# A change to a kernel

A Trainium2 kernel in Tile. Each change is traced through the code before it is run; then its result is given, and at the end why.

## The inputs

From the reference program:

~~~python
D_MODEL = 2048
BATCH = 1
SEQ = 128
DEPTH = 2
DEC_BATCH = 1
DEC_SEQ = 128
PAST_LEN = 128
GRID_W = 64
HEAD_DIM = 128
MLA_HEADS = D_MODEL // (2 * HEAD_DIM)
MLA_Q_LORA = 3 * D_MODEL // 8
MLA_KV_LORA = D_MODEL // 4
MLA_NOPE_DIM = 128
MLA_ROPE_DIM = 64
MLA_V_DIM = 128
GQA_HEADS = D_MODEL // (2 * HEAD_DIM)
GQA_KV_HEADS = 2
DIFF_HEADS = D_MODEL // (2 * HEAD_DIM)
D_FF = ((8 * D_MODEL // 3 + 255) // 256) * 256
CONV_W = 3
ROPE_BASE = 10000.0
EPS = 1e-6
Q_BLOCK = 128
N_EVEN = (DEPTH + 1) // 2
N_ODD = DEPTH // 2
N_IN_AB = MLA_Q_LORA + MLA_KV_LORA + MLA_ROPE_DIM + (GQA_HEADS + 2 * GQA_KV_HEADS) * HEAD_DIM
N_IN_C = DIFF_HEADS * (2 * HEAD_DIM + 2 * HEAD_DIM + 2 * HEAD_DIM)
MLA_SCALE = (MLA_NOPE_DIM + MLA_ROPE_DIM) ** -0.5
HEAD_SCALE = HEAD_DIM ** -0.5
kernel_name = "hybrid_mla_gqa_diffattn_convffn_prefix_dit_step"
~~~

The reference program's inputs, by name, type and shape:

~~~text
x_prompt: float32 [1, 128, 2048]
x_sample: float32 [1, 128, 2048]
cache_mla_ckv: float32 [1, 1, 128, 512]
cache_mla_krope: float32 [1, 1, 128, 64]
cache_gqa_k: float32 [1, 1, 128, 2, 128]
cache_gqa_v: float32 [1, 1, 128, 2, 128]
cache_diff_k: float32 [1, 1, 128, 8, 2, 128]
cache_diff_v: float32 [1, 1, 128, 8, 256]
c: float32 [1, 2048]
c_ctx: float32 [2048]
w_ada: float32 [2, 2048, 12288]
b_ada: float32 [2, 12288]
g_norm_mix: float32 [2, 2048]
g_norm_ffn: float32 [2, 2048]
w_in_ab: float32 [1, 2048, 2880]
g_mla_q: float32 [1, 768]
w_mla_q_up: float32 [1, 768, 1536]
g_mla_kv: float32 [1, 512]
w_mla_kv_up: float32 [1, 512, 2048]
g_gqa_q: float32 [1, 128]
g_gqa_k: float32 [1, 128]
w_out_ab: float32 [1, 2048, 2048]
w_in_c: float32 [1, 2048, 6144]
lambda_q1: float32 [1, 128]
lambda_k1: float32 [1, 128]
lambda_q2: float32 [1, 128]
lambda_k2: float32 [1, 128]
g_diff_sub: float32 [1, 256]
w_out_c: float32 [1, 2048, 2048]
w_ffn_up: float32 [2, 2048, 11264]
w_ffn_conv: float32 [2, 3, 11264]
b_ffn_conv: float32 [2, 11264]
w_ffn_down: float32 [2, 5632, 2048]
g_final: float32 [2048]
~~~

## The kernel

This version passes the check below. Parts that the changes do not touch are left out, as marked.

~~~python
# ... lines 1 to 5 stand in the diff
from concourse import mybir
from concourse._compat import with_exitstack
F32 = mybir.dt.float32
F32R = mybir.dt.float32r
BF16 = mybir.dt.bfloat16
AF = mybir.ActivationFunctionType
ALU = mybir.AluOpType
AX = mybir.AxisListType
PSUM = bass.MemoryType.PSUM
P = 128
D = 2048
KD = D // P
T = 128
# ... lines 19 to 21 left out
NL = 2
# ... lines 23 to 27 left out
NFF = D_FF // P
# ... lines 29 to 32 left out
_FIELDS = [
    ("ident", 128), ("ones", 128), ("inv", 5), ("mhalf", 16),
# ... lines 35 to 40 left out
_AT = {}
# ... lines 42 to 54 left out
LAST_LATE = ([(c, k) for c in range(3) for k in range(8)] + [(c, k) for c in range(3) for k in range(8, 14)]
# ... lines 56 to 63 left out
FEATS += [(1, j, q) for j in (1, 0) for q in range(4)]
FEATS += [(1, 2, 0)]
FEATS += [(1, j, q) for j in (4, 3) for q in range(4)]
FEATS += [(1, 5, 1), (1, 5, 2), (1, 5, 3)]
# ... lines 68 to 77 stand in the diff
    small = ctx.enter_context(tc.tile_pool(name="small", bufs=4))
    pacc = ctx.enter_context(tc.tile_pool(name="pacc", bufs=3, space=PSUM))
# ... lines 80 to 93 stand in the diff
    def C(name):
        a, w = _AT[name]
        return cst[:, a:a + w]
    ident, ones = C("ident"), C("ones")
# ... lines 98 to 102 left out
    scl = T_(keep, [P, NL, 2, KD, 2], "scl")
    condw = T_(keep, [P, KD, 32], "condw")
    pool.memset(condw, 0.0)
    act.activation(condw[:, :, 0:2], C("cond").rearrange("p (k r) -> p k r", r=2), AF.Silu)
# ... lines 107 to 113 stand in the diff
            if next(g, chains) is chains:
                chains.remove(g)
    def start(g):
        if next(g, chains) is not chains:
            chains.append(g)
    def flush():
        while chains:
# ... lines 121 to 123 left out
    def stat_add(st, src, n):
# ... lines 125 to 133 left out
        else:
            pool.tensor_tensor(out=st["acc"], in0=st["acc"], in1=sq, op=ALU.add)
    def rstd(cols, n):
        v = T_(small, [P, 2], "rv")
        at = 0
        for ps in cols:
            w = n // len(cols)
            dve.tensor_scalar(out=v[:, at:at + w], in0=ps, scalar1=EPS, scalar2=None, op0=ALU.add)
            at += w
# ... lines 143 to 147 left out
    def att_bank():
        return T_(ppool["att"], [P, 512], "att", bufs=3)
    def stat_rstd(st, width, bank=bank):
        ps = bank()
# ... lines 152 to 156 left out
    def diagonal(r, cols):
        dg = T_(tmp, [P, 2 * T], "diag", bufs=1)
        for i, c in enumerate(cols):
# ... lines 160 to 162 left out
    def spread(dg, cols=(0, 1), bank=bank):
        ps = bank()
        n = len(cols) * T
        pe.matmul(ps[:, :n], ones, dg[:, :n], start=True, stop=True)
        return ps[:, :n]
    def split(out_hi, out_lo, src, pin=lambda i: i):
        pin(act.copy(out_hi, src))
        pin(dve.tensor_tensor(out=out_lo, in0=src, in1=out_hi.bitcast(F32), op=ALU.subtract))
    fine = [False]
    class Weights:
        def __init__(self, src, nblk, per_tile, cycle=0):
            self.src, self.nblk, self.per = src, nblk, per_tile
            self.cycle = cycle
            self.at, self.blocks = 0, []
            self.half = None
        def load(self):
            raw = T_(wpool, [P, 4, 512], "raw").rearrange("p g n -> p (g n)")
            sp.dma_start(out=raw, in_=self.src[self.at])
            self.at += 1
            return raw
        def ahead(self, pin):
            if not self.half:
                self.half = [self.load(), 0]
            raw, lo = self.half
            self.blocks += self.halves(raw, lo, pin)
            self.half = None if lo else [raw, 8]
        def halves(self, raw, lo, pin=lambda i: i):
            wh = T_(wpool, [P, 1024], "wh", F32R, bufs=4)
            wl = T_(wpool, [P, 1024], "wl", F32R, bufs=4)
            split(wh, wl, raw[:, lo * P:(lo + 8) * P], pin)
            return [(wh[:, b * P:(b + 1) * P], wl[:, b * P:(b + 1) * P]) for b in range(8)]
        def chunk(self):
            while len(self.blocks) < self.nblk:
# ... lines 196 to 199 left out
                if self.cycle:
                    n = min(n, self.cycle - self.at * n % (-(-self.cycle // n) * n))
                n *= self.nblk if self.per < TB else 1
                raw = T_(wpool, [P, 4, 512], "raw").rearrange("p g n -> p (g n)")
                sp.dma_start(out=raw[:, :n * P], in_=self.src[self.at, :, :n * P])
                self.at += 1
                n0 = FINE if fine[0] else 8
                for lo in range(0, n, n0):
                    hi = min(lo + n0, n)
                    w = (hi - lo) * P
                    if lo % 8 == 0:
                        wh_ = T_(wpool, [P, 1024], "wh", F32R, bufs=4)
                        wl_ = T_(wpool, [P, 1024], "wl", F32R, bufs=4)
                    at = lo % 8 * P
                    wh, wl = wh_[:, at:at + w], wl_[:, at:at + w]
                    split(wh, wl, raw[:, lo * P:hi * P])
                    for b in range(hi - lo):
                        s = slice(b * P, (b + 1) * P)
                        self.blocks.append((wh[:, s], wl[:, s]))
# ... lines 219 to 225 stand in the diff
        count = [0] * 3
        for n, (c, k) in enumerate(order):
            if mid and n == len(order) // 2:
                mid()
# ... lines 230 to 232 left out
            a, b = count[c] == 0, count[c] == KD - 1
            count[c] += 1
            pin(pe.matmul(ps[c][:, :NT], wh, xh(k), start=a, stop=False))
            pin(pe.matmul(ps[c][:, :NT], wh, xl(k), start=False, stop=False))
# ... lines 237 to 243 stand in the diff
            k = (i + first) % (last + 1)
            wh, wl = blocks[k]
            fixed(pe.matmul(ps[:, :n], wh, xh(k), start=(i == 0), stop=False))
            fixed(pe.matmul(ps[:, :n], wh, xl(k), start=False, stop=False))
            if between and i == (last + 1) // 2:
                between()
            fixed(pe.matmul(ps[:, :n], wl, xh(k), start=False, stop=(i == last)))
        return ps[:, :n]
    ada = {"i": 2, "t": 0, "due": 0.0}
    feat = {"i": 0, "unit": None, "due": 0.0}
    stage = ["ab"]
    pinned = [False]
    done = set()
    later = []
    def row_tile(l, j, q, t, odd="draw"):
        src = A["w_ada"][l, j, q, t]
        if t % 2 == 0 or odd != "draw":
            raw = T_(wpool, [P, 4, 512], "raw") if odd == "raw" and t % 2 else T_(wpool, [P, 4, 512], "araw", bufs=1)
            sp.dma_start(out=raw, in_=src)
            return [raw[:, g] for g in range(4)]
        out = []
        for h in range(2):
            raw = T_(wpool, [P, 2, 512], "draw", bufs=2)
            sp.dma_start(out=raw, in_=src[:, 2 * h:2 * h + 2])
            out += [raw[:, g] for g in range(2)]
        return out
    def load_half(j, h, raws):
        out = []
        for t in (0, 1):
            if raws:
                raw = T_(wpool, [P, 4, 512], "raw")
                sp.dma_start(out=raw, in_=A["w_ada"][0, j, 0, 2 * h + t])
# ... lines 276 to 280 left out
    def half_unit(j, h, raws, pin=lambda i: i):
        ps = T_(ppool["ada"], [P, 512], "ada", bufs=1)
        for k in range(KD):
            g = k % 4
            pin(pe.matmul(ps[32 * g:32 * g + 32, :NT], condw[:, k, :], raws[k],
                          start=(k < 4), stop=(k >= KD - 4), skip_group_check=True))
        am = T_(tmp, [P, 512], "am", bufs=1)
        act.copy(am[:, :NT], ps[:, :NT])
        pt = T_(ppool["ada"], [P, 512], "ada", bufs=1)
        for b in range(2):
            pe.transpose(pt[:, b * P:(b + 1) * P], am[:, b * P:(b + 1) * P], ident)
        at = slice(2 * h, 2 * h + 2)
        out = mod[:, 0, j, at]
        dve.tensor_reduce(out=out, in_=pt[:, :NT].rearrange("p (b g r) -> p b r g", b=2, g=4)[:, :, 0:2],
                          axis=AX.X, op=ALU.add)
        dve.tensor_tensor(out=out, in0=out, in1=vector("bada", 0, j, 0)[:, at], op=ALU.add)
        if j == 1:
            dve.scalar_tensor_tensor(out=scl[:, 0, 0, at], in0=out, scalar=1.0,
                                     in1=vector("gmix", 0, 0, 0)[:, at], op0=ALU.add, op1=ALU.mult)
        if h == 1:
            done.add((0, j, 0))
    def vector(name, l, j, q):
        at = (l * _AT[name][1] // NL) + j * KD + 4 * q
        return C(name)[:, at:at + 4, None].to_broadcast([P, 4, 2])
    def ada_finish(l, j, q):
        got = dict(ada)
# ... lines 307 to 310 left out
        def turn(pin=None):
            pt = bank() if pin else T_(ppool["ada"], [P, 512], "ada", bufs=1)
            pin = pin or (lambda i: i)
            for b in range(4):
                pin(pe.transpose(pt[:, b * P:(b + 1) * P], got["am"][:, b * P:(b + 1) * P], ident))
            out = mod[:, l, j, 4 * q:4 * q + 4]
            dve.tensor_reduce(out=out, in_=pt.rearrange("p (b g r) -> p b r g", b=4, g=4)[:, :, 0:2],
                              axis=AX.X, op=ALU.add)
            biased(l, j, q)
        return [copy, turn]
    def biased(l, j, q):
        out = mod[:, l, j, 4 * q:4 * q + 4]
        dve.tensor_tensor(out=out, in0=out, in1=vector("bada", l, j, q), op=ALU.add)
        scales(l, j, q, out)
    def scales(l, j, q, out):
        if j in (1, 4):
            dve.scalar_tensor_tensor(out=scl[:, l, j // 4, 4 * q:4 * q + 4], in0=out, scalar=1.0,
                                     in1=vector("gmix" if j == 1 else "gffn", l, 0, q),
# ... lines 329 to 337 stand in the diff
            out = mod[:, l, j, 4 * q + t]
            halves = [(0, 4)] if whole and t % 2 == 0 else [(0, 2), (2, 2)]
            part = T_(small, [P, 2], "part") if len(halves) > 1 else None
            for g, n in halves:
                raw = T_(wpool, [P, 4, 512], "araw", bufs=1) if n == 4 else T_(wpool, [P, 2, 512], "draw", bufs=2)
                sp.dma_start(out=raw, in_=A["w_ada"][l, j, q, t][:, g:g + n])
                for c in range(2):
                    if whole:
# ... lines 346 to 352 stand in the diff
                        accum_out=out[:, c:c + 1] if g + n == 4 else part[:, c:c + 1]))
                    if (t, g + n, c) == (3, 4, 1):
                        scales(l, j, q, mod[:, l, j, 4 * q:4 * q + 4])
                    yield n / 4
    def feature_step():
        if feat["unit"] is None:
            feat["unit"] = feature_unit(*FEATS[feat["i"]], stage[0][:3] == "ffn")
        cost = next(feat["unit"])
        if FEATS[feat["i"]] in done:
            feat["i"] += 1
            feat["unit"] = None
        return cost
    def sum_rows(t, raw, ps=None):
        if t == 0:
            ada["ps"] = ps or T_(ppool["ada"], [P, 512], "ada", bufs=1)
        for g in range(4):
# ... lines 369 to 375 stand in the diff
        if ada["i"] >= until:
            return
        l, j, q = ROWS[ada["i"]]
        t, g = divmod(ada["t"], 4)
        if g == 0:
            ada["raw"] = row_tile(l, j, q, t, "raw" if ada["i"] < 4 else "draw" if ada["i"] < 8 else "araw")
        if g == 3:
            sum_rows(t, ada["raw"])
        ada["t"] += 1
        if ada["t"] == 16:
            later.extend(ada_finish(l, j, q))
            ada["i"] += 1
            ada["t"] = 0
    def pump(rows, feats=0.0, until=None):
        until = until or RLIMIT[stage[0]]
        step()
        ada["due"] += rows
        while ada["due"] >= 0.25:
            if ada["i"] >= until and not later:
                ada["due"] = 0.0
                break
            ada["due"] -= 0.25
            row_step(until)
        feat["due"] += feats
        while feat["due"] >= 0.5 and feat["i"] < FLIMIT[stage[0]]:
            feat["due"] -= feature_step()
    def ensure(l, j, qs=range(4)):
        for u in [(l, j, q) for q in qs]:
            while u in ROWS and ada["i"] <= ROWS.index(u):
                row_step()
            while u in FEATS and u not in done:
                feature_step()
            while u not in done:
                later.pop(0)()
# ... lines 410 to 416 stand in the diff
            pin(eng.tensor_tensor(out=hx[:, c, NT:2 * NT], in0=h, in1=hx[:, c, :NT].bitcast(F32),
                                  op=ALU.subtract))
        for c in chunks:
            h = T_(tmp, [P, NT], "nt", bufs=4)
            pin(dve.tensor_tensor(out=h, in0=x[:, c], in1=rb, op=ALU.mult))
            for g in range(2):
# ... lines 423 to 425 left out
                if g == 0:
                    pin(dve.tensor_scalar(out=h[:, s], in0=h[:, s], scalar1=a_, scalar2=b_,
                                          op0=ALU.mult, op1=ALU.add))
                else:
                    pin(act.activation(h[:, s], h[:, s], AF.Identity, scale=a_, bias=b_))
            pin(act.copy(hx[:, c, :NT], h))
            lows.append((c, h))
            if not fixed or len(lows) > 1:
                low(*lows.pop(0))
        for c, h in lows:
            low(c, h)
    def modulated(st, l, which, W, fixed):
        ensure(l, 3 * which + 1)
        ensure(l, 3 * which)
        while later:
            later.pop(0)()
        u = ROWS[ada["i"]]
# ... lines 443 to 450 left out
        modulate(hx, rb, l, which, range(KD), fixed)
        ada["i"] += 1
        rest = ada_finish(*u)
        def last_rows():
# ... lines 455 to 461 stand in the diff
            W.ahead(lambda i: i)
        return hx, ps, [last_rows, turn]
    def residual(ps, l, which, c, st=None):
        for g in range(2):
            s = slice(g * T, (g + 1) * T)
            dve.scalar_tensor_tensor(out=x[:, c, s], in0=ps[:, s],
                                     scalar=mod[:, l, 3 * which + 2, c, g:g + 1],
                                     in1=x[:, c, s], op0=ALU.mult, op1=ALU.add)
        if st is not None:
            stat_add(st, x[:, c], KD)
    def rope(dst, src, heads, half, cn, sn):
# ... lines 473 to 475 left out
        for a in range(0, P, 2 * half):
            lo, hi = slice(a, a + half), slice(a + half, a + 2 * half)
            for to, of in ((hi, lo), (lo, hi)):
# ... lines 479 to 481 left out
        dve.tensor_tensor(out=dst, in0=dst, in1=t[:, :heads], op=ALU.add)
    def softmax_parts(s, mx, sums, rs, const, p):
# ... lines 484 to 486 left out
        if rs is None:
# ... lines 488 to 491 left out
        for g, c in ((0, slice(0, T)), (1, slice(T, 3 * T))):
            act.activation(p[:, c], s[:, c], AF.Exp, bias=nmx[:, g:g + 1],
                           scale=const if rs is None else rs[:, g:g + 1],
                           accum_out=sums[:, g:g + 1])
    def transposed(pl, p):
        pt = T_(ppool["att"], [P, 512], "att", bufs=3)
        for b in range(3):
            pe.transpose(pt[:, b * T:(b + 1) * T], p[:, b * T:(b + 1) * T], ident)
        o = T_(pl, [P, 3 * T], "pT", bufs=2)
        act.copy(o, pt[:, :3 * T])
        return o
    def head_ab(pl, pairs, rs, v, hx, c):
        s = T_(ppool["att"], [P, 512], "att", bufs=3)
        for g, ks in ((0, slice(0, T)), (1, slice(T, 3 * T))):
            for i, (q, k) in enumerate(pairs):
# ... lines 507 to 510 left out
        p = T_(pl, [P, 3 * T], "p", bufs=2)
# ... lines 512 to 516 left out
        yield
        pT = transposed(pl, p)
        yield
        o = T_(ppool["att"], [P, 512], "att", bufs=3)
        pe.matmul(o[:, 0:T], v(0), pT[:, 0:T], start=True, stop=True)
        pe.matmul(o[:, T:NT], v(1), pT[:, T:2 * T], start=True, stop=False)
        pe.matmul(o[:, T:NT], v(2), pT[:, 2 * T:], start=False, stop=True)
# ... lines 524 to 531 stand in the diff
                kr = T_(ab, [P, 3 * T], "kr")
# ... lines 533 to 543 stand in the diff
                rsm = T_(ab, [P, 2], "rsmla")
                pr = T_(pj, [P, 15, NT], "proj")
                ck, kb, vb = pr[:, 6:10], pr[:, 11:13], pr[:, 13:15]
                sq, sk = stat_init(), stat_init()
                def queries(c):
# ... lines 549 to 554 left out
                    if c == 5:
                        yield
                        yield
# ... lines 558 to 560 left out
                def latents(c):
                    stat_add(sk, ck[:, c], 4)
                    if c == 3:
                        yield
                        yield
                        r = stat_rstd(sk, 512)
                        yield
                        dg = diagonal(r, (0, 1))
                        yield
                        rb = spread(dg)
                        for i in range(4):
# ... lines 572 to 574 left out
                            for g, to in ((0, slice(0, T)), (1, slice(2 * T, 3 * T))):
                                split(kv_in[:, i, 0, to], kv_in[:, i, 1, to],
                                      ck[:, i, g * T:(g + 1) * T])
                        sp.dma_start(out=A["o_ckv"], in_=ck[:, :, 0:T])
                def key_rope():
                    act.copy(kr[:, 0:T], pr[:, 10, 0:T])
                    sp.dma_start(out=A["o_krope"], in_=kr[0:64, 0:T])
                    rope(kr[:, None, 2 * T:], pr[:, 10:11, T:], 1, 32, "rcm", "rsm")
                    yield
                def keys(c):
                    s2 = T_(tmp, [P, NT], "sq", bufs=2)
                    act.activation(s2, kb[:, c], AF.Square)
                    yield
# ... lines 588 to 592 left out
                    yield
                    dg = diagonal(r, (0, 1))
                    yield
                    dve.scalar_tensor_tensor(out=kb[:, c], in0=kb[:, c], scalar=C("gkn"),
                                             in1=spread(dg), op0=ALU.mult, op1=ALU.mult)
                    act.copy(kg[:, c, 0:T], kb[:, c, 0:T])
# ... lines 599 to 601 left out
                def values(c):
                    pt = T_(ppool["att"], [P, 512], "att", bufs=3)
                    for g in range(2):
                        pe.transpose(pt[:, g * T:(g + 1) * T], vb[:, c, g * T:(g + 1) * T], ident)
                    act.copy(vg[:, 0, c], pt[:, 0:T])
                    act.copy(vg[:, 2, c], pt[:, T:NT])
                    if c == 1:
                        sp.dma_start(out=A["o_gqa_v"], in_=vg[:, 0])
                    yield
                def finish(c):
                    if c < 6:
                        start(queries(c))
                    elif c < 10:
                        start(latents(c - 6))
                    elif c == 10:
                        start(key_rope())
                    elif c < 13:
                        start(keys(c - 11))
                    elif c == 14:
                        start(values(0))
                    elif c == 15:
                        start(values(1))
                def part(W, k0, n, first, rate, between=None, **kw):
                    for c in range(23):
                        ps = gemm(W.chunk(), lambda k: hx[:, k0 + k, :NT], lambda k: hx[:, k0 + k, NT:2 * NT])
                        to = pr[:, c] if c < 15 else qb[:, c - 15]
                        if first:
                            act.copy(to, ps)
                        else:
                            dve.tensor_tensor(out=to, in0=to, in1=ps, op=ALU.add)
                        if between:
                            between(c)
                        pump(rate, **kw)
                second = {}
                def second_half(c):
                    if c == 2:
                        second[1] = load_half(1, 1, False)
                    elif c == 8:
                        half_unit(1, 1, second[1])
                        second[0] = load_half(0, 1, False)
                    elif c == 15:
                        half_unit(0, 1, second[0])
                    elif c > 15:
                        pump(2 * RATE["in"], until=4)
                for h in range(2):
                    modulate(hx, rb0, 0, 0, range(2 * h, 2 * h + 2))
                    W = Weights(A["w_in_ab"][3 * h:3 * h + 3], 2, 8, cycle=23)
# ... lines 649 to 652 left out
                W = Weights(A["w_in_ab"][6:], 4, 4, cycle=23)
                for q in range(1, 4):
# ... lines 655 to 658 left out
                        caches()
                        load_row()
                    modulate(hx, rb0, 0, 0, range(4 * q, 4 * q + 4))
                    if q < 3:
# ... lines 663 to 669 stand in the diff
                WK = Weights(A["w_kv_up"], 4, 4)
                qh, qlo = (lambda k: ql[:, k, :NT]), (lambda k: ql[:, k, NT:])
                kh, klo = (lambda k: kv_in[:, k, 0]), (lambda k: kv_in[:, k, 1])
                qn, qr = {}, None
                def gqa_query(h):
# ... lines 675 to 677 left out
                    yield
# ... lines 679 to 686 left out
                def gqa(h):
                    k = kg[:, h // 4]
                    return head_ab(hp, [(qb[:, h], k)], rsb[:, h], lambda b: vg[:, b, h // 4], o, 8 + h)
                def mla(h, qnh, qrh, knh, vh):
                    half = slice(64 * (h % 2), 64 * (h % 2) + 64)
                    return head_ab(hp, [(qnh, knh), (qrh[half], kr[half])], rsm,
# ... lines 693 to 695 left out
                for h in range(8):
                    if h % 2 == 0:
                        for i in range(2):
                            ps = gemm(WQ.chunk(), qh, qlo)
                            qn[h + i] = T_(hp, [P, NT], "qn", bufs=4)
# ... lines 701 to 705 left out
                        qr = T_(hp, [P, NT], "qr", bufs=2)
# ... lines 707 to 713 left out
                    kn = T_(hp, [P, 3 * T], "kn", bufs=2)
# ... lines 715 to 717 left out
                    vt = T_(hp, [P, 3 * T], "vt", bufs=2)
                    act.copy(vt, ps)
                    pump(RATE["heads"], FRATE["heads"])
                    def values_and_head(h, vt, *a):
                        pt = T_(ppool["att"], [P, 512], "att", bufs=3)
                        for b in range(3):
                            pe.transpose(pt[:, b * T:(b + 1) * T], vt[:, b * T:(b + 1) * T], ident)
                        vm = T_(hp, [P, 3, P], "vm", bufs=2)
                        act.copy(vm.rearrange("p b d -> p (b d)"), pt[:, :3 * T])
                        yield
                        yield from mla(h, *a, vm)
# ... lines 729 to 731 left out
        W = Weights(A["w_out_ab"], KD, 1)
        oh, ol = (lambda k: o[:, k, :NT]), (lambda k: o[:, k, NT:2 * NT])
        for c in range(KD):
            fine[0] = c >= KD - QUIET[1]
            residual(gemm(W.chunk(), oh, ol, first=8), l, 0, c, st)
            quiet = c >= KD - QUIET[1]
            pump(0 if quiet else RATE["out0"], 0 if quiet else FRATE["out0"])
    def mixer_c(cp, hx, W, ready, todo, st):
        l = 1
        lm = T_(cp, [P, 2], "lm")
# ... lines 742 to 748 stand in the diff
        dve.scalar_tensor_tensor(out=nlam, in0=ex[:, 1:2], scalar=-LAMBDA_INIT, in1=ex[:, 0:1],
                                 op0=ALU.add, op1=ALU.subtract)
        xh, xl = (lambda k: hx[:, k, :NT]), (lambda k: hx[:, k, NT:2 * NT])
        product = lambda: ready.pop(0) if ready else gemm(W.chunk(), xh, xl, between=todo.pop(0) if todo else None)
        T_(cp, [P, SHIFT // 4 - 24], "pad")
        o_all = T_(cp, [P, KD, ROW], "oall", F32R)
        def project(h):
            q = T_(cp, [P, 2, NT], "dq", bufs=2)
            k = T_(cp, [P, 2, 3 * T], "dk", bufs=2)
            v = T_(cp, [P, 3, 2 * P], "dv", bufs=2)
            sp.dma_start(out=k[:, :, T:2 * T], in_=A["cache_diff_k"][:, 2 * h:2 * h + 2])
            sp.dma_start(out=v[:, 1], in_=A["cache_diff_v"][:, h])
# ... lines 761 to 763 left out
            for dst, to in ((q, T), (k, 2 * T)):
                for i in range(2):
                    ev = T_(cp, [P, NT], "dev", bufs=2)
# ... lines 767 to 770 left out
            sp.dma_start(out=A["o_diff_k"][:, 2 * h:2 * h + 2], in_=k[:, :, 0:T])
            pt = T_(ppool["att"], [P, 512], "att", bufs=3)
            for i in range(2):
                ev = T_(cp, [P, NT], "dev", bufs=2)
# ... lines 775 to 781 left out
            sp.dma_start(out=A["o_diff_v"][:, h], in_=v[:, 0])
            return q, k, v
        def attend(h, q, k, v):
            mx = T_(small, [P, 2, 2], "dmx")
            sums = T_(small, [P, 2, 2], "dsums")
            pj = []
            for j in range(2):
                s = T_(ppool["att"], [P, 512], "att", bufs=3)
# ... lines 790 to 792 left out
                p = T_(cp, [P, 3 * T], f"p{j}", bufs=1)
                softmax_parts(s, mx[:, j], sums[:, j], None, HEAD_SCALE, p)
                pj.append(p)
# ... lines 796 to 799 left out
            for g, ks in ((0, slice(0, T)), (1, slice(T, 3 * T))):
                dve.tensor_scalar(out=pj[1][:, ks], in0=pj[1][:, ks], scalar1=nl[:, g:g + 1],
                                  scalar2=None, op0=ALU.mult)
                dve.scalar_tensor_tensor(out=pj[0][:, ks], in0=pj[0][:, ks],
                                         scalar=rec[:, 0, g:g + 1], in1=pj[1][:, ks],
                                         op0=ALU.mult, op1=ALU.add)
            yield
            pT = transposed(cp, pj[0])
            yield
            o = T_(ppool["att"], [P, 512], "att", bufs=3)
# ... lines 810 to 813 left out
            on = T_(cp, [P, 2, NT], "on", bufs=1)
# ... lines 815 to 818 left out
            pool.tensor_scalar(out=var, in0=ss, scalar1=1.0 / 256, scalar2=EPS,
                               op0=ALU.mult, op1=ALU.add)
# ... lines 821 to 827 left out
            yield
            pt = T_(ppool["att"], [P, 512], "att", bufs=3)
# ... lines 830 to 834 left out
            split(o_all[:, 2 * h:2 * h + 2, :NT], o_all[:, 2 * h:2 * h + 2, NT:2 * NT], src)
# ... lines 836 to 839 left out
        W = Weights(A["w_out_c"], KD, 1)
        oh, ol = (lambda k: o_all[:, k, :NT]), (lambda k: o_all[:, k, NT:2 * NT])
        ready = first_three(W, oh, ol, LAST_LATE)
        for c in range(KD):
            fine[0] = c >= KD - QUIET[2]
            residual(ready.pop(0) if ready else gemm(W.chunk(), oh, ol), l, 0, c, st)
# ... lines 846 to 849 left out
        while later:
            later.pop(0)()
    def ffn(hx, W, ready, todo, l, st):
        xh, xl = (lambda k: hx[:, k, :NT]), (lambda k: hx[:, k, NT:2 * NT])
# ... lines 854 to 866 stand in the diff
                y3 = y.rearrange("p (g t) -> p g t", g=2)
                p3 = ps.rearrange("p (g t) -> p g t", g=2)
                pin(dve.scalar_tensor_tensor(out=y3[:, :, 1:], in0=p3[:, :, :T - 1],
                                             scalar=cw[:, 0, m:m + 1], in1=y3[:, :, 1:],
                                             op0=ALU.mult, op1=ALU.add))
                pin(dve.scalar_tensor_tensor(out=y3[:, :, :T - 1], in0=p3[:, :, 1:],
                                             scalar=cw[:, 2, m:m + 1], in1=y3[:, :, :T - 1],
                                             op0=ALU.mult, op1=ALU.add))
                if early:
                    W.ahead(pin)
                return y
            def up(q):
                gs = []
                for i in range(q * KQ, (q + 1) * KQ):
# ... lines 881 to 886 left out
                    act.activation(gate, gate, AF.Silu)
                    dve.tensor_tensor(out=val, in0=gate, in1=val, op=ALU.mult)
                    g = T_(fp, [P, ROW], "g", F32R, bufs=KQ)
                    split(g[:, :NT], g[:, NT:2 * NT], val)
                    gs.append(g)
# ... lines 892 to 904 left out
            while feat["i"] < FLIMIT[stage[0]]:
                feature_step()
    with banks("pab") as ppool["ada"]:
        ppool["att"] = ppool["ada"]
        for c in range(0, KD, 4):
# ... lines 910 to 916 stand in the diff
                act.activation(sq[-1], x[:, c:c + 4], AF.Square)
            for a, b in ((0, 1), (2, 3), (0, 2)):
                dve.tensor_tensor(out=sq[a], in0=sq[a], in1=sq[b], op=ALU.add)
# ... lines 920 to 928 stand in the diff
        W = Weights(A["w_up"][0], KD, 1)
        hx, ready, todo = modulated(st, 0, 1, W, False)
    stage[0] = "ffn0"
# ... lines 932 to 938 stand in the diff
        load_cw(1)
        st = stat_init()
        mixer_c(cp, hx, W, ready, todo, st)
        W = Weights(A["w_up"][1], KD, 1)
        hx, ready, todo = modulated(st, 1, 1, W, True)
    stage[0] = "ffn1"
    st = stat_init()
    ffn(hx, W, ready, todo, 1, st)
    rb = norm_scale(st)
    for c in range(KD):
        dve.scalar_tensor_tensor(out=x[:, c], in0=x[:, c], scalar=C("gfin")[:, c:c + 1], in1=rb,
# ... lines 950 to 955 stand in the diff
    col = np.tile(np.arange(GRID_W), n_rows).astype(np.float32)
    n_freq = rot_dim // 4
    freqs = np.float32(10000.0) ** (-np.arange(n_freq, dtype=np.float32) / np.float32(n_freq))
    ang = np.concatenate([row[:, None] * freqs, col[:, None] * freqs], axis=-1).astype(np.float32)
# ... lines 960 to 963 left out
def _feat(v):
    v = v.reshape(*v.shape[:-1], -1, P)
    return np.moveaxis(v, -1, 0)
def _blocks(w, order, per_tile):
    k, m = w.shape
    w = w.reshape(k // P, P, m // P, P)[:, :, order]
    w = w.transpose(2, 1, 0, 3)
    n = len(order)
# ... lines 972 to 976 left out
def _layout(i):
    f = {}
    f["ident"] = np.eye(P, dtype=np.float32)
    f["ones"] = np.ones((P, P), np.float32)
# ... lines 981 to 994 left out
    a["wconv"] = _feat(np.concatenate([i["w_ffn_conv"], i["b_ffn_conv"][:, None]], 1))
    xs = np.stack([i["x_prompt"][0], i["x_sample"][0]])
    a["xT"] = xs.reshape(2, T, KD, P).transpose(3, 2, 0, 1)
    a["cache_ckv"] = i["cache_mla_ckv"][0, 0].reshape(T, 4, P).transpose(2, 1, 0)
    kr = i["cache_mla_krope"][0, 0].T
    a["cache_krope"] = np.concatenate([kr, kr], 0)
    a["cache_gqa_k"] = i["cache_gqa_k"][0, 0].transpose(2, 1, 0)
    a["cache_gqa_v"] = i["cache_gqa_v"][0, 0]
# ... lines 1003 to 1025 left out
    order = [b + 2 * h + j for h in range(8) for b in (0, 16, 32) for j in range(2)]
    a["w_in_c"] = _blocks(i["w_in_c"][0], order, 1)
    a["w_out_c"] = _blocks(i["w_out_c"][0], range(16), 1)
    order = [b + m for m in range(NFF) for b in (0, NFF)]
# ... lines 1030 to 1038 left out
def kernel(**inputs):
# ... lines 1040 to 1043 left out
    A = {}
    for n, a in arrays.items():
        A[n] = nc.dram_tensor(n, a.shape, F32, kind="ExternalInput").ap()
    for n, s in _OUTS.items():
        A[n] = nc.dram_tensor(n, s, F32, kind="ExternalOutput").ap()
# ... lines 1049 to 1061 left out
~~~

## The check

Each version is built for the chip and then run in the instruction-level simulator with its race detector on. The run must end, and the outputs must be finite and agree with the reference within bounds. A version can fail by a data race, a semaphore race, a deadlock, NaN or inf, wrong values, a read of memory that it has not written, or a refusal by the build. The simulator fills memory that was never written with NaN and refuses most reads of bytes that still belong to an earlier tile. Tile gives a tile its slot at its first write; tiles of one tag take their slots in the order in which the code first writes them, while other ready work may be reordered; a deadlock over slots is found when the kernel is built. The race detector takes semaphore waits and drains, with what follows from them, as order. Queue order serves between TensorE's matmuls and transposes, except in the row-tile case below; on another engine it does not order a compute instruction's write after an earlier compute instruction's read, whatever the distance. It also counts as data races, when nothing orders them, two engines on one PSUM bank and 32-partition quadrant, reads included; two matmuls from different row tiles of one tiling mode into one bank and quadrant; and two Pool instructions in which different Q7 cores both read or both write the same 16 partitions, the cores being counted from each operand's start partition. A wait on an engine's compute instruction covers its earlier compute instructions. Most reads of SBUF or PSUM bytes last written under another tensor's name are refused, padding included.

## Change 1, to the kernel above

~~~diff
--- before.py
+++ after.py
@@ -1,5 +1,5 @@
 import math
-from contextlib import ExitStack
+from contextlib import ExitStack, contextmanager
 import numpy as np
 import concourse.bass as bass
 import concourse.tile as tile
@@ -68,10 +68,274 @@
 RLIMIT = {"ab": 14, "ffn0": 15, "c": 18, "ffn1": 19}
 FLIMIT = {"ab": 6, "ffn0": 18, "c": 26, "ffn1": 29}
 INV = {2048: 0, 768: 1, 512: 2, 128: 3, 256: 4}
+ENGINES = ["SP", "PE", "Activation", "DVE", "Pool"]
+HOP = 120.0
+BATCH = 600.0
+PATIENCE = 2500.0
+AHEAD = 450
+REACH = 300
+class Wall:
+    engine = None
+    def __init__(self, pools):
+        self.pools, self.need, self.after, self.est = pools, None, [], 0.0
+def AS_IS(i):
+    return i
+def size(ap):
+    n = 1
+    for s in ap.ap[1:]:
+        n *= s[1]
+    return n
+_masks = {}
+def mask(b):
+    shape = b.tensor.shape
+    row = 1
+    for s in list(shape)[1:]:
+        row *= s
+    key = (row, b.offset, tuple(tuple(s) for s in b.ap))
+    if key in _masks:
+        return _masks[key]
+    cell = max(1, row // 1024)
+    at = b.offset % row
+    starts = [at]
+    dims = [tuple(s) for s in b.ap[1:]]
+    span = 1
+    while dims and dims[-1][0] <= max(span, cell):
+        s, n = dims.pop()
+        span = (n - 1) * s + span
+    for s, n in dims:
+        starts = [a + s * k for a in starts for k in range(n)]
+    m = 0
+    for a in starts:
+        lo, hi = a // cell, (a + span - 1) // cell
+        m |= ((1 << (hi - lo + 1)) - 1) << lo
+    out = m
+    _masks[key] = out
+    return out
+class Op:
+    def __init__(self, n, ins):
+        self.n, self.ins = n, ins
+        self.engine = str(ins.engine).split(".")[-1]
+        self.after = []
+        self.est = 0.0
+        self.main = self.low = self.set = False
+        self.late = 0.0
+        kind = type(ins).__name__
+        aps = [a for a in list(ins.ins) + list(ins.outs) if getattr(a, "bass_ap", None) is not None]
+        w = max(size(a) for a in aps)
+        two = sum(size(a) == w for a in ins.ins if getattr(a, "bass_ap", None) is not None)
+        self.bytes = 0
+        if self.engine == "SP":
+            o = ins.outs[0]
+            self.bytes = 4 * size(o) * o.ap[0][1]
+            self.cost = 330.0
+        elif kind == "InstMatmult":
+            mv = ins.ins[0]
+            n = size(mv)
+            self.main = mv.dtype == F32R
+            self.late = 170.0
+            if self.main:
+                self.cost = n * 0.4427
+            elif ins.outs[0].ap[0][1] == 32:
+                self.cost = 0.43 * n
+            else:
+                self.cost = max((1 if ins.is_transpose else 2) * (n * 0.843 + 1), 110.0)
+        elif self.engine == "DVE":
+            if kind == "InstCustomDveAnt":
+                self.cost, self.late, self.low = 138 + 1.042 * w, 160.0, True
+            elif kind == "InstTensorScalarPtr" and two == 1 and w >= 128 and len(aps) <= 3:
+                self.cost, self.late = 140 + 0.5 * w, 80.0
+            else:
+                self.cost, self.late = 80 + 1.045 * w, 80.0
+        elif self.engine == "Activation":
+            self.cost, self.late = 160 + 0.84 * w, 40.0
+            if kind == "InstActivation":
+                self.cost += 60 + 140 * (len(ins.outs) > 1)
+        else:
+            self.cost = 700.0 if kind == "InstTensorTensor" and w < 8 else 250 + 2.7 * w
+class Order:
+    def __init__(self, tc, nc):
+        self.tc, self.nc = tc, nc
+        self.home, self.turn = {}, {}
+        self.gone, self.wall = {}, {}
+    def tile(self, pl, ap, tag, bufs):
+        name = ap.tensor.name
+        key = (pl.id, tag)
+        line = self.turn.setdefault(key, [])
+        self.home[name] = (key, len(line), bufs or pl._bufs, pl.id, pl.space == PSUM)
+        line.append(name)
+    @contextmanager
+    def pool(self, **kw):
+        space = kw.get("space")
+        with self.tc.tile_pool(**kw) as p:
+            self.wall[p.id] = Wall(self.gone.get(space, ()))
+            yield p
+        self.gone[space] = self.gone.get(space, ()) + (p.id,)
+    def settle(self):
+        block = [i for i in self.nc.cur_bb.bb.instructions if type(i).__name__ != "BassTilePoolBoundary"]
+        ops = [Op(n, i) for n, i in enumerate(block)]
+        self.depend(ops)
+        for line in self.place(ops).values():
+            for a, b in zip(line, line[1:]):
+                self.tie(b, a)
+        for line in self.turn.values():
+            firsts = [self.first[n] for n in line if n in self.first]
+            for a, b in zip(firsts, firsts[1:]):
+                if a.engine != b.engine:
+                    self.tie(b, a)
+    def tie(self, b, a):
+        self.tc.add_manual_dep(b.ins, a.ins.name, mybir.DependencyInfo(
+            mybir.DependencyClass.NoSync, mybir.DependencyReason.DATA), reason="order")
+    def depend(self, ops):
+        wrote, read, users = {}, {}, {}
+        self.first = {}
+        pool_users, walls = {}, []
+        for op in ops:
+            op.uses = []
+            for aps, out in ((op.ins.ins, False), (op.ins.outs, True)):
+                for a in aps:
+                    b = getattr(a, "bass_ap", None)
+                    if b is not None and b.tensor.name in self.home:
+                        op.uses.append((b, out))
+                        users.setdefault(b.tensor.name, {})[op] = True
+                        pool_users.setdefault(self.home[b.tensor.name][3], {})[op] = True
+        for op in ops:
+            need = {}
+            for b, out in op.uses:
+                name = b.tensor.name
+                m = 1 if self.home[name][4] else mask(b)
+                for w, o in wrote.get(name, ()):
+                    if w & m:
+                        need[o] = True
+                if m == 1 and not out:
+                    for r, o in read.get(name, ()):
+                        if o.engine == op.engine:
+                            need.setdefault(o, False)
+                if out:
+                    for r, o in read.get(name, ()):
+                        if r & m:
+                            need[o] = True
+                    wrote[name] = [(w, o) for w, o in wrote.get(name, ()) if w & ~m] + [(m, op)]
+                    read[name] = [(r, o) for r, o in read.get(name, ()) if r & ~m]
+                else:
+                    read.setdefault(name, []).append((m, op))
+                if name in self.first:
+                    need.setdefault(self.first[name], False)
+                else:
+                    self.first[name] = op
+                    key, n, bufs, pid, _ = self.home[name]
+                    line = self.turn[key]
+                    if n and line[n - 1] in self.first:
+                        need.setdefault(self.first[line[n - 1]], False)
+                    if n >= bufs:
+                        for o in users.get(line[n - bufs], ()):
+                            need.setdefault(o, True)
+                    elif pid in self.wall:
+                        wall = self.wall[pid]
+                        if wall.need is None:
+                            wall.need = {o: False for q in wall.pools for o in pool_users.get(q, ())}
+                            walls.append(wall)
+                        need[wall] = False
+            need.pop(op, None)
+            op.need = need
+        for op in walls + ops:
+            for o in op.need:
+                o.after.append(op)
+        self.walls = walls
+    def place(self, ops):
+        lines = {}
+        ready = {}
+        for op in self.walls + ops:
+            op.left = len(op.need)
+        done_walls = [w for w in self.walls if not w.left]
+        def release(o, x):
+            o.est = max(o.est, x)
+            o.left -= 1
+            if not o.left:
+                if isinstance(o, Wall):
+                    for k in o.after:
+                        release(k, o.est)
+                else:
+                    ready.setdefault(o.engine, []).append(o)
+                    dirty.add(o.engine)
+        dirty = set(ENGINES)
+        for op in ops:
+            if not op.left:
+                ready.setdefault(op.engine, []).append(op)
+                op.est = 0.0
+        engines = ENGINES
+        for w in done_walls:
+            for k in w.after:
+                release(k, 0.0)
+        mains = [o for o in ops if o.main]
+        front = 0
+        free = {e: 0.0 for e in engines}
+        best = {e: None for e in engines}
+        mode = ["r"]
+        end_dma = [0.0]
+        def choose(e):
+            c = ready.get(e)
+            if c and e != "PE":
+                limit = mains[front].n + (AHEAD if e == "SP" else REACH) if front < len(mains) else 1 << 30
+                c = [o for o in c if o.n <= limit]
+            if not c:
+                return None
+            t = free[e]
+            now = [o for o in c if o.est <= t + 30]
+            if e == "PE":
+                big = [o for o in now if o.main]
+                sides = [o for o in now if not o.main]
+                if sides and (mode[0] == "f" or not big or sum(o.cost for o in sides) >= BATCH
+                              or t - min(o.est for o in sides) >= PATIENCE):
+                    return t, min(sides, key=lambda o: o.n)
+                if big:
+                    return t, min(big, key=lambda o: o.n)
+            elif now:
+                o = min(now, key=lambda o: o.n)
+                if o.low:
+                    soon = [k for k in c if not k.low and k.est < t + o.cost * 0.5 and k.n < o.n + 400]
+                    if soon:
+                        o = min(soon, key=lambda k: k.est)
+                        return o.est, o
+                return t, o
+            o = min(c, key=lambda o: (o.est, o.n))
+            return max(t, o.est), o
+        left = len(ops)
+        while left:
+            for e in dirty:
+                best[e] = choose(e)
+            dirty = set()
+            e = min((x for x in engines if best[x]), key=lambda x: best[x][0])
+            t, op = best[e]
+            ready[e].remove(op)
+            lines.setdefault(e, []).append(op)
+            left -= 1
+            cost, late = op.cost, op.late
+            if e == "PE":
+                m = "r" if op.main else "f"
+                if m != mode[0]:
+                    cost += 90
+                    mode[0] = m
+            if e == "SP":
+                end_dma[0] = max(t + 1300, end_dma[0]) + op.bytes / 400.0
+                done = end_dma[0] + 900
+            else:
+                done = t + cost + late
+            free[e] = t + cost
+            op.set = True
+            dirty.add(e)
+            if op.main:
+                while front < len(mains) and mains[front].set:
+                    front += 1
+                dirty |= {"SP", "DVE", "Activation", "Pool"}
+            for o in op.after:
+                data = o.need[op] and not (e == "PE" and o.engine == "PE")
+                release(o, (done + (0 if o.engine == e else HOP)) if data else t)
+        return lines
 @with_exitstack
 def step_kernel(ctx: ExitStack, tc: tile.TileContext, A: dict):
     nc = tc.nc
     pe, dve, act, pool, sp = nc.tensor, nc.vector, nc.scalar, nc.gpsimd, nc.sync
+    order = Order(tc, nc)
     keep = ctx.enter_context(tc.tile_pool(name="keep", bufs=1))
     wpool = ctx.enter_context(tc.tile_pool(name="wpool", bufs=3))
     tmp = ctx.enter_context(tc.tile_pool(name="tmp", bufs=2))
@@ -80,14 +344,16 @@
     pmisc = ctx.enter_context(tc.tile_pool(name="pmisc", bufs=1, space=PSUM))
     ppool = {}
     def banks(name):
-        return tc.tile_pool(name=name, bufs=1, space=PSUM)
+        return order.pool(name=name, bufs=1, space=PSUM)
     uid = [0]
     def nm(s):
         uid[0] += 1
         return f"{s}_{uid[0]}"
     def T_(pl, shape, tag, dt=F32, bufs=None):
         kw = {} if bufs is None else {"bufs": bufs}
-        return pl.tile(shape, dt, tag=tag, name=nm(tag), **kw)
+        ap = pl.tile(shape, dt, tag=tag, name=nm(tag), **kw)
+        order.tile(pl, ap, tag, bufs)
+        return ap
     T_(wpool, [P, 48], "pad", bufs=1)
     cst = T_(keep, [P, NCONST], "cst")
     sp.dma_start(out=cst, in_=A["cst"])
@@ -107,7 +373,7 @@
     condb = T_(keep, [P, 2, D], "condb")
     def load_cw(l):
         ada["cw"] = T_(keep, [P, 4, 2 * NFF], "convw")
-        tc.keep_in_program_order(sp.dma_start(out=ada["cw"], in_=A["wconv"][:, l]))
+        (sp.dma_start(out=ada["cw"], in_=A["wconv"][:, l]))
     chains = []
     def step():
         for g in list(chains):
@@ -219,7 +485,7 @@
             out, self.blocks = self.blocks[:self.nblk], self.blocks[self.nblk:]
             return out
     def first_three(W, xh, xl, order, mid=None, fixed=False):
-        pin = tc.keep_in_program_order if fixed else lambda i: i
+        pin = AS_IS if fixed else lambda i: i
         raws = [W.load() for _ in range(3)]
         ps = [T_(pacc, [P, 512], "acc") for _ in range(3)]
         blocks = {(c, h): W.halves(raws[c], 8 * h) for c, h in ((0, 0), (1, 0), (2, 0), (0, 1))}
@@ -237,7 +503,7 @@
             pin(pe.matmul(ps[c][:, :NT], wl, xh(k), start=False, stop=b))
         return [p[:, :NT] for p in ps]
     def gemm(blocks, xh, xl, n=NT, first=0, between=None):
-        fixed = lambda i: tc.keep_in_program_order(i) if between else i
+        fixed = lambda i: (i) if between else i
         ps = T_(pacc, [P, 512], "acc")
         last = len(blocks) - 1
         for i in range(last + 1):
@@ -329,9 +595,9 @@
                                      op0=ALU.add, op1=ALU.mult)
         done.add((l, j, q))
     def load_row():
-        tc.keep_in_program_order(sp.dma_start(out=condb, in_=A["condb"]))
+        (sp.dma_start(out=condb, in_=A["condb"]))
         for r in range(2):
-            tc.keep_in_program_order(act.activation(condb[:, r], condb[:, r], AF.Silu))
+            (act.activation(condb[:, r], condb[:, r], AF.Silu))
     def feature_unit(l, j, q, whole):
         at = _AT["bada"][0] + (l * 6 + j) * KD + 4 * q
         for t in range(4):
@@ -346,7 +612,7 @@
                         junk = T_(feat["pool"], [P, D], "junk")[:, :n * 512]
                     else:
                         junk = T_(tmp, [P, n * 512], "junk", BF16, bufs=1)
-                    tc.keep_in_program_order(dve.tensor_tensor_reduce(
+                    (dve.tensor_tensor_reduce(
                         out=junk, in0=raw.rearrange("p g n -> p (g n)"), in1=condb[:, c, g * 512:(g + n) * 512],
                         scale=1.0, scalar=cst[:, at + t:at + t + 1] if g == 0 else part[:, c:c + 1],
                         op0=ALU.mult, op1=ALU.add,
@@ -369,7 +635,7 @@
             i = pe.matmul(ada["ps"][32 * g:32 * g + 32, :], condw[:, 4 * t + g, :], raw[g],
                           start=(t == 0), stop=(t == 3), skip_group_check=True)
             if pinned[0]:
-                tc.keep_in_program_order(i)
+                (i)
     def row_step(until=len(ROWS)):
         if later:
             later.pop(0)()
@@ -410,7 +676,7 @@
     def norm_scale(st):
         return spread(diagonal(stat_rstd(st, D), (0, 1)))
     def modulate(hx, rb, l, which, chunks, fixed=False):
-        pin = tc.keep_in_program_order if fixed else lambda i: i
+        pin = AS_IS if fixed else lambda i: i
         lows = []
         def low(c, h):
             eng = dve if (c % 4 == 0 if fixed else c % 2 == 0) else pool
@@ -455,7 +721,7 @@
             sum_rows(3, raws[3])
             rest[0]()
         def turn():
-            rest[1](tc.keep_in_program_order)
+            rest[1](AS_IS)
         ps = first_three(W, lambda k: hx[:, k, :NT], lambda k: hx[:, k, NT:2 * NT],
                          AS_MADE if fixed else IN_TURN, lambda: sum_rows(2, raws[2]), fixed)
         if fixed:
@@ -524,8 +790,8 @@
         split(hx[:, c, :NT], hx[:, c, NT:2 * NT], o[:, :NT])
     def mixer_ab(hx, rb0, st):
         l = 0
-        with tc.tile_pool(name="ab", bufs=1) as ab:
-            with tc.tile_pool(name="abp", bufs=1) as pj:
+        with order.pool(name="ab", bufs=1) as ab:
+            with order.pool(name="abp", bufs=1) as pj:
                 T_(ab, [P, SHIFT // 4], "pad")
                 kv_in = T_(ab, [P, 4, 2, 3 * T], "kv_in", F32R)
                 ckc = T_(pj, [P, 4, T], "ckc")
@@ -533,11 +799,11 @@
                 kg = T_(ab, [P, 2, 3 * T], "kg")
                 vg = T_(ab, [P, 3, 2, P], "vg")
                 def caches():
-                    tc.keep_in_program_order(sp.dma_start(out=ckc, in_=A["cache_ckv"]))
+                    (sp.dma_start(out=ckc, in_=A["cache_ckv"]))
                     split(kv_in[:, :, 0, T:2 * T], kv_in[:, :, 1, T:2 * T], ckc)
-                    tc.keep_in_program_order(sp.dma_start(out=kr[:, T:2 * T], in_=A["cache_krope"]))
-                    tc.keep_in_program_order(sp.dma_start(out=kg[:, :, T:2 * T], in_=A["cache_gqa_k"]))
-                    tc.keep_in_program_order(sp.dma_start(out=vg[:, 1], in_=A["cache_gqa_v"]))
+                    (sp.dma_start(out=kr[:, T:2 * T], in_=A["cache_krope"]))
+                    (sp.dma_start(out=kg[:, :, T:2 * T], in_=A["cache_gqa_k"]))
+                    (sp.dma_start(out=vg[:, 1], in_=A["cache_gqa_v"]))
                 ql = T_(ab, [P, 6, 2 * NT], "ql", F32R)
                 qb = T_(ab, [P, 8, NT], "qb")
                 rsb = T_(ab, [P, 8, 2], "rsb")
@@ -663,7 +929,7 @@
                         part(W, 4 * q, 4, False, RATE["in"], until=2 * (q + 2))
                     else:
                         part(W, 4 * q, 4, False, RATE["in3"], finish)
-            with tc.tile_pool(name="abh", bufs=1) as hp:
+            with order.pool(name="abh", bufs=1) as hp:
                 o = T_(keep, [P, KD, ROW], "hx", F32R)
                 load_cw(0)
                 WQ = Weights(A["w_q_up"], 6, 2)
@@ -742,7 +1008,7 @@
         la = C("lam")
         dve.tensor_tensor(out=lm, in0=la[:, 0:2], in1=la[:, 2:4], op=ALU.mult)
         ps = att_bank()
-        tc.keep_in_program_order(pe.matmul(ps[:, 0:2], ones, lm, start=True, stop=True))
+        (pe.matmul(ps[:, 0:2], ones, lm, start=True, stop=True))
         ex = T_(cp, [P, 2], "ex")
         act.activation(ex, ps[:, 0:2], AF.Exp)
         nlam = T_(cp, [P, 1], "nlam")
@@ -854,13 +1120,13 @@
         product = lambda: ready.pop(0) if ready else gemm(W.chunk(), xh, xl, between=todo.pop(0) if todo else None)
         WD = Weights(A["w_down"][l], KQ, TB)
         cw = ada["cw"]
-        with tc.tile_pool(name=f"ffn{l}", bufs=1) as fp, banks(f"pffn{l}") as pf:
+        with order.pool(name=f"ffn{l}", bufs=1) as fp, banks(f"pffn{l}") as pf:
             feat["pool"] = pf
             feat["due"] = 0.0
             T_(fp, [P, SHIFT // 4], "pad")
             def conv(m):
                 early = l > 0 and bool(ready)
-                pin = tc.keep_in_program_order if early else lambda i: i
+                pin = AS_IS if early else lambda i: i
                 ps = product()
                 y = T_(fp, [P, NT], "cv", bufs=3)
                 pin(act.activation(y, ps, AF.Identity, scale=cw[:, 1, m:m + 1], bias=cw[:, 3, m:m + 1]))
@@ -910,7 +1176,7 @@
             sp.dma_start(out=x[:, c:c + 4], in_=A["xT"][:, c:c + 4])
         first = {1: load_half(1, 0, False), 0: load_half(0, 0, True)}
         ps = [bank(), att_bank()]
-        with tc.tile_pool(name="squares", bufs=1) as sp_:
+        with order.pool(name="squares", bufs=1) as sp_:
             sq = []
             for c in range(0, KD, 4):
                 sq.append(T_(sp_, [P, 4, NT], "sq4", bufs=4))
@@ -920,9 +1186,9 @@
             for c in range(4):
                 for g in range(2):
                     pe.matmul(ps[g][:, 0:1], sq[0][:, c, g * T:(g + 1) * T], inv(D), start=(c == 0), stop=(c == 3))
-        half_unit(1, 0, first[1], tc.keep_in_program_order)
+        half_unit(1, 0, first[1], AS_IS)
         rb0 = spread(diagonal(rstd([p[:, 0:1] for p in ps], 2), (0, 1)))
-        half_unit(0, 0, first[0], tc.keep_in_program_order)
+        half_unit(0, 0, first[0], AS_IS)
         hx = T_(keep, [P, KD, ROW], "hx", F32R)
         st = stat_init()
         mixer_ab(hx, rb0, st)
@@ -932,7 +1198,7 @@
     st = stat_init()
     ffn(hx, W, ready, todo, 0, st)
     stage[0] = "c"
-    with tc.tile_pool(name="cc", bufs=1) as cp, banks("pc") as ppool["ada"]:
+    with order.pool(name="cc", bufs=1) as cp, banks("pc") as ppool["ada"]:
         ppool["att"] = ppool["ada"]
         W = Weights(A["w_in_c"], KD, 1)
         hx, ready, todo = modulated(st, 1, 0, W, True)
@@ -950,6 +1216,7 @@
                                  op0=ALU.mult, op1=ALU.mult)
         if c % 4 == 3:
             sp.dma_start(out=A["o_y"][:, c - 3:c + 1], in_=x[:, c - 3:c + 1])
+    order.settle()
 def _rope_tables(rot_dim):
     n_rows = T // GRID_W
     row = np.repeat(np.arange(n_rows), GRID_W).astype(np.float32)
~~~

### Trace

1. The hunks in order.
- Import of `contextmanager`.
- New host-side code: `mask`, `Op`, `Order` with `tile`, `pool`, `settle`, `tie`, `depend`, `place`. No device instruction; only `NoSync` edges through `tc.add_manual_dep`.
- `order = Order(tc, nc)`; `banks` goes through `order.pool`; `T_` records each tile in `home` and `turn`.
- `load_cw`, `first_three`, `gemm`, `load_row`, `feature_unit`, `sum_rows`, `modulate`, `turn`, `caches`, the `lam` matmul, `conv`, both `half_unit` calls: `tc.keep_in_program_order` is removed or becomes `AS_IS`.
- Pools `ab`, `abp`, `abh`, `ffn{l}`, `squares`, `cc` open through `order.pool`.
- `order.settle()` at the end of `step_kernel`.
No shape, slot count, bank or operand changes.

2. Names. `first_three(W, xh, xl, order, ...)` has a parameter `order` that shadows the object. Inside it, `T_` is a closure of `step_kernel` and resolves `order` there, so `order.tile` reaches the `Order`. `settle` runs while `keep`, `wpool`, `tmp`, `small`, `pacc`, `pmisc` are open on `ctx`; only pool boundaries are filtered from `block`.

3. Can a race appear? The edges add order on top of Tile's own tracking of reads and writes, which still emits the semaphores. The removed pins were ordering constraints among instructions. Every engine now gets a full chain, `self.tie(b, a)` for neighbours in `lines[e]`, so the question becomes whether that chain agrees with data order, slot order and PSUM group order.

4. Data order in `depend`. A read or write needs every earlier writer with `w & m`; a write needs every earlier reader with `r & m`. Entries are dropped only when fully covered (`if w & ~m`), and the covering op itself needs the dropped one, so order carries on transitively. `mask` ignores partitions, which only adds edges. Coverage test, `hx` with row `16*ROW`, cell about 8: `hx[:, c, :NT]` has `ap[1:] = [(1,256)]`, popped, span 256, one run of cells. `y3[:, :, 1:]`, row 256, cell 1: dims (128,2),(1,127); span 127, 128 > 127 stops the merge, starts 1 and 129. Broadcast `(0,2)` pops with span 1, then `(1,4)` gives span 4. Masks round outward to cells, so an overlap is never lost. All needs point from a lower trace index to a higher one, apart from step 6.

5. PSUM groups. For PSUM tiles `m = 1`, so each matmul into a tile needs the previous writer of that tile. In `sum_rows`, t=0, g=0..3 carry `start=True` on partitions 0, 32, 64, 96, then t=1..3 accumulate, in trace order. The Trainium skill (PSUM — Partial Sum Buffer) states that a starting matmul clears bits only in its bank and the quadrants it writes, so these four groups stay independent. Matmuls into other tiles may now fall between; two live tiles sit in different banks. `gemm` trips i=0, 8, 15 keep their wh·xh, wh·xl, wl·xh order by the same rule. The reader of `ps` needs the last writer, which is the `stop` matmul.
The row-tile pair in `mla`, `qrh[half], kr[half]`, accumulates into `s` after the full-K matmul. Order inside `s` is unchanged, and heads h and h+1 write separate `att` tiles, so no new same-bank pair of row tiles forms.

6. Slot order. A tile's first op needs `self.first[line[n - 1]]` and, for `n >= bufs`, all users of `line[n - bufs]`. Those users come from the whole trace, so an edge may point forward in trace index. Run for `wh`, bufs 4, in `first_three`: tiles 0..3 are (0,0),(1,0),(2,0),(0,1). Tile 4 needs every matmul on tile 0, which the `order` list issues earlier for c=0, k<8. Round-robin is stricter than a free pool. A cycle arises only if some use of a tile depends, directly or through other ops, on the first write of the tile `bufs` places later. `acc`, bufs 3: `ready.pop(0)` drains the three oldest-first, and `gemm` then takes one tile at a time, so no such use shows. `raw`, bufs 3, is shared by `W.load`, `chunk`, `row_tile` and `load_half`; its lifetimes in `modulated` rest on lines left out.
Unwritten tiles such as `pad` never enter `first`. Each `pad` is alone in its key, so no count is skewed.

7. Does the modelled order satisfy real slots? When tile n is first written, all users of tiles up to n−bufs precede it in the placement (chain through `first[line[n-1]]`). At most bufs−1 of that tag are then live, so a slot is free. All same-engine edges follow one topological placement, and the cross-engine ties `firsts` follow needs already in it when creation order equals first-write order. If `line[n-1]` is written after `line[n]`, that need is skipped, yet the cross-engine tie is still added. `wh` is always first written by `act.copy`, `wl` by DVE, `raw` by SP, `acc` by PE: same engine, no tie. `sq` is written by `act.activation`; `junk` by DVE. No reversed mixed-engine pair shows in the printed lines.

8. Pool reuse. `Wall(self.gone.get(space, ()))` makes the first `bufs` tiles of each tag in a new pool wait on all users of closed pools in that space. Sequence for SBUF: `squares` closes, `ab` and `abp` open behind it, `abh` waits on `abp`, `ffn0` on all four, `cc`, then `ffn1`. For PSUM: `pab`, `pffn0`, `pc`, `pffn1`. Users of a closed pool all lie earlier in the trace. One special case: `hx` in `keep`, bufs 1, is allocated again as `o` in `abh`; step 6 makes its first `split` wait on all users of the prior `hx`, which end in `part`. The wall reproduces the wait Tile needs for reused bytes, so no op is chained ahead of a release it depends on.

9. Can `place` stall? Non-PE ops are held to `o.n <= mains[front].n + 300` (450 for SP). The front main's needs have lower index when edges point backward, so they pass the limit, and PE has no limit. A forward slot edge onto a non-PE user more than 300 instructions past the front would empty `best` and make `min` raise at build. For `wh` in `first_three` and for `acc`, users of tile n−bufs lie before tile n's first write, as traced in step 6.

10. Untracked state. DRAM tensors are outside `home`; inputs are only read and each output region is written once. `tensor_tensor_reduce` passes its partial through `part`, whose second half reads `part[:, c:c+1]` after `accum_out` wrote it; that holds if the scalar operand is listed in `ins.ins`, which is not printed. Should the op expand into a main instruction and an accumulator read, the Trainium skill (DVE: scalar operands, raw-bit mode, write accounting and state across instructions) warns that such state escapes access-pattern analysis. `Op` treats it as one `InstCustomDveAnt`, and `len(ins.outs) > 1` treats `accum_out` on ScalarE as a second output of one instruction, so each is one op in the chain. `Op.__init__` takes `max` over `aps`; an instruction with no access pattern would raise, and the printed kernel issues none.

11. Weighing. Arithmetic, operands and space are as before; the change only fixes one order per engine, derived from a graph that covers data, PSUM tiles, slots and pools. The riskiest new element is the total chain against slot release: a missed wait would show as a deadlock at build. It is closed by `need.setdefault(o, True)` over `users.get(line[n - bufs])` and by `need[wall] = False`. Residual risk: a deadlock first, a Python refusal in `place` or `Op` second. The forecast is a pass.

Verdict before the run: it passes the check (chance of passing: 66 in 100).

### Result

The version passed the check. It also gave the right result on a Trainium2 chip.

## Why change 1 passed

A near version deadlocked:

~~~text
DeadlockException: Deadlock detected!
Tile draw_978_4801 (needed by I-4802, InstDMACopy from kernel.py::607) is waiting for a slot of tag 'draw' of pool 'wpool' (bufs=2); all of that tag's slots are held by draw_964_4724, draw_967_4730.
If the tiles on a line above must be live at the same time, raise bufs= for their tag or give some of them another tag.
  line 1314, in kernel: with tile.TileContext(nc, schedule_with_timeline_sim=True) as tc:
~~~

From that version to this one:

~~~diff
--- before.py
+++ after.py
@@ -219,5 +219,7 @@
                 else:
                     read.setdefault(name, []).append((m, op))
-                if name not in self.first:
+                if name in self.first:
+                    need.setdefault(self.first[name], False)
+                else:
                     self.first[name] = op
                     key, n, bufs, pid, _ = self.home[name]
~~~

The weak place is the first write of a tile. The rule comes from the check: Tile gives a slot at the first write. `Order` models the slot wait on one op only, `self.first[name]`, which gets `users.get(line[n - bufs])` or, for the first `bufs` tiles of a tag in a pool opened by `order.pool`, `need[wall]`. A later op on the same tile whose mask is disjoint from the first write has no data edge to it. Examples are `wl_[:, at:at + w]` under `fine[0]`, or `hx[:, c, NT:2 * NT]` for another `c`. The line `need.setdefault(self.first[name], False)` holds every such op behind the first in `place`, so in that order the modelled first write comes first.

The near version lacks that line. There `place` can put such an op ahead of the slot wait, and `tie` chains its engine behind it while the old holder's users stand later. The message shows `draw_978_4801` waiting for one of the 2 `draw` slots, held by `draw_964_4724` and `draw_967_4730`. A `draw` tile is written whole by one `dma_start`, so it is likely the victim. Its readers, the matmuls of `sum_rows` or `dve.tensor_tensor_reduce`, likely stood behind a misplaced write on another tag. The message does not name that write. The kernel before the change had no total chain per engine, so Tile ordered around real slots. The right result on the chip comes from its own run.

The trace in hindsight. Step 7 decided it, but it assumed the op in `self.first` is a tile's real first write and never cited `need.setdefault(self.first[name], False)`. Step 11 names the slot and wall edges as what closes the deadlock risk; the near version has both and deadlocked. Step 4 is false in "a lower trace index to a higher one": a need points from an op to an earlier one. Step 6 (`raw` lifetimes, the `first_three` order lists) and step 4's "cell about 8" rested on left-out lines; step 10 guessed at `ins.ins` and at the kind `InstCustomDveAnt`. Step 8's last sentence leans on the same uncited line, since the wall too is put on the first op alone. The pass settles the stall in `place`, the `max` in `Op.__init__` and the order through `part`.

To carry over. When a change fixes one order per engine from its own model of slot waits, check that every op on a tile, including writes to disjoint parts, is held behind the op that carries the slot wait. Otherwise the real first write comes early and the chain can deadlock over slots.
